# A change to a kernel

A Trainium2 kernel in raw Bass. Each change is traced through the code before it is run; then its result is given, and at the end why.

## The inputs

From the reference program:

~~~python
D_MODEL = 1024
BATCH = 1
SEQ = 512
DEPTH = 2
CHUNK = 64
N_EVEN = (DEPTH + 1) // 2
N_ODD = DEPTH // 2
LRU_WIDTH = 512
LRU_BLOCKS = 8
LRU_BLOCK = LRU_WIDTH // LRU_BLOCKS
LRU_CONV = 4
LRU_C = 8.0
SB_HEADS = 8
SB_HEAD_DIM = 64
SB_WIDTH = SB_HEADS * SB_HEAD_DIM
SB_QBLOCK = 128
EVEN_IN = 2 * LRU_WIDTH + 3 * SB_WIDTH
EVEN_MIX = LRU_WIDTH + SB_WIDTH
SW_HEADS = 16
SW_KV_HEADS = 4
SW_GROUPS = SW_HEADS // SW_KV_HEADS
SW_HEAD_DIM = 64
SW_WINDOW = 128
SW_WINDOW_CHUNKS = SW_WINDOW // CHUNK
ODD_IN = (SW_HEADS + 2 * SW_KV_HEADS) * SW_HEAD_DIM
ROPE_THETA = 10000.0
D_FF = 2816
FFN_CONV = 3
RMS_EPS = 1e-6
kernel_name = "hybrid_rglru_stickbreak_swa_convffn"
~~~

The reference program's inputs, by name, type and shape:

~~~text
x: float32 [1, 512, 1024]
positions: int32 [1, 512]
even_w_in: float32 [1, 1024, 2560]
even_conv_w: float32 [1, 4, 512]
even_conv_b: float32 [1, 512]
lru_w_a: float32 [1, 8, 64, 64]
lru_b_a: float32 [1, 8, 64]
lru_w_x: float32 [1, 8, 64, 64]
lru_b_x: float32 [1, 8, 64]
lru_lambda: float32 [1, 512]
even_w_out: float32 [1, 1024, 1024]
odd_w_qkv: float32 [1, 1024, 1536]
odd_sinks: float32 [1, 16]
odd_w_o: float32 [1, 1024, 1024]
ffn_w_up: float32 [2, 1024, 5632]
ffn_conv_w: float32 [2, 3, 5632]
ffn_conv_b: float32 [2, 5632]
ffn_w_down: float32 [2, 2816, 1024]
norm_mix_pre: float32 [2, 1024]
norm_mix_post: float32 [2, 1024]
norm_ffn_pre: float32 [2, 1024]
norm_ffn_post: float32 [2, 1024]
~~~

## The kernel

This version passes the check below. Parts that the changes do not touch are left out, as marked.

~~~python
from contextlib import ExitStack
import numpy as np
import concourse.bass as bass
from concourse import mybir
F32 = mybir.dt.float32
F32R = mybir.dt.float32r
BF16 = mybir.dt.bfloat16
I32 = mybir.dt.int32
ALU = mybir.AluOpType
ACT = mybir.ActivationFunctionType
AX = mybir.AxisListType
P = 128
T = 512
D = 1024
DT = D // P
TT = T // P
LRU = 512
LT = LRU // P
HD = 64
SB_HEADS = 8
F = 2816
FT = F // P
CHUNK = 64
NCH = T // CHUNK
KV = 4
# ... lines 26 to 28 left out
RING = 3
UK = 8
DOWN_K = [(0, 8), (8, 16), (16, FT)]
N_IN, N_OUT, N_UP, N_DOWN, N_QKV = 10, 4, FT, 4 * len(DOWN_K), 6
U_IN = 0
U_OUT = [N_IN, 0]
U_UP = [U_OUT[0] + N_OUT, 0]
U_DOWN = [U_UP[0] + N_UP, 0]
U_QKV = U_DOWN[0] + N_DOWN
U_OUT[1] = U_QKV + N_QKV
U_UP[1] = U_OUT[1] + N_OUT
# ... lines 40 to 46 stand in the diff
V_ROWSF = 4 * 2 * FT
def group_of(u):
    shift = 0
    for layer in range(2):
        if u >= U_DOWN[layer] + N_DOWN:
            shift += G_SHIFT
        elif u >= U_DOWN[layer]:
            return U_DOWN[layer] - shift + (u - U_DOWN[layer]) // len(DOWN_K)
    return u - shift
def dmas_of(u):
    for layer in range(2):
# ... lines 58 to 62 left out
def build(nc, io, out):
# ... lines 64 to 88 left out
    hx_hi = place("hx_hi", [P, DT, T], F32R)
    hx_lo = place("hx_lo", [P, DT, T], F32R)
    const = place("const", [P, 4 * P + 2], F32)
    ident, ones, tri, mask = (const[:, P * i:P * i + P] for i in range(4))
# ... lines 93 to 98 left out
    nlam = place("nlam", [P, LT], F32)
    plam = place("plam", [P, LT], F32)
# ... lines 101 to 108 left out
    sumsq = place("sumsq", [P, T], F32)
# ... lines 110 to 118 left out
    sq = [at(f"sq{b}", [P, T], F32, tmp0 + 2 * b * T * 4) for b in range(2)]
# ... lines 120 to 136 left out
    y_hi = inbig("y_hi", [P, DT, T], F32R)
    y_lo = inbig("y_lo", [P, DT, T], F32R)
    mix0 = big.at_
    assert start_end + 2 * LT * P * 4 <= mix0
    lru_a = at("lru_a", [P, LT, T], F32, big0 + LT * T * 4)
    lru_th = at("lru_th", [P, LT, T], F32, big0 + (DT + LT) * T * 4)
# ... lines 143 to 146 left out
    xc = inbig("xc", [P, LT, T], F32)
    gr = inbig("gr", [P, LT, T], F32)
    lru_r = inbig("lru_r", [P, LT, T], F32)
    lru_i = inbig("lru_i", [P, LT, T], F32)
    big.at_ = att0
    SPAN = sum(T - P * j for j in range(TT))
    OFF = [0, T, 2 * T, T + (T - P)]
    z_s = [inbig(f"z_s{b}", [P, SPAN], F32) for b in range(3)]
    sp_lo = [at(f"sp_lo{b}", [P, SPAN], F32R, big.at_ + b * SPAN * 4) for b in range(2)]
    sp = [inbig(f"sp{b}", [P, SPAN], F32) for b in range(2)]
    sp_hi = [inbig("sp_hi0", [P, SPAN], F32R), at("sp_hi1", [P, SPAN], F32R, tmp0)]
# ... lines 158 to 167 left out
    ps = es.enter_context(nc.psum_tensor("ps", [P, 8 * T], F32))
    def bank(b, n=1):
        return ps[:, T * b:T * (b + n)]
    def group_banks(g):
        return 2 * (g % 3)
# ... lines 173 to 176 left out
    w_hi_done, w_lo_done, unit_done, group_evac = (sem(n) for n in (
        "w_hi_done", "w_lo_done", "unit_done", "group_evac"))
    zeroed, consts_cast, vec_mm, vec_done, xt_mm, xt_copied = (sem(n) for n in (
        "zeroed", "consts_cast", "vec_mm", "vec_done", "xt_mm", "xt_copied"))
    hx_hi_done, hx_ready, post_t, x_new, m_copied = (sem(n) for n in (
        "hx_hi_done", "hx_ready", "post_t", "x_new", "m_copied"))
    sq_done, sum_done, ms_mm, std_done, rcol_done, diag_done, bc_mm, rbc_done = (sem(n) for n in (
        "sq_done", "sum_done", "ms_mm", "std_done", "rcol_done", "diag_done", "bc_mm", "rbc_done"))
    setup_v, setup_a = sem("setup_v"), sem("setup_a")
    xc_center, xc_tap, gate_mm, gate_act, lru_act, lru_dve = (sem(n) for n in (
        "xc_center", "xc_tap", "gate_mm", "gate_act", "lru_act", "lru_dve"))
    y_hi_done, y_ready = sem("y_hi_done"), sem("y_ready")
    z_mm, z_copied, abs_done, exp_done, ln_done, sp_done, sp_hi_done, sp_lo_done = (sem(n) for n in (
# ... lines 190 to 202 left out
    def ffn_vec(layer, what, j):
        return FFN_TAPS + V_ROWSF * layer + 2 * FT * what + j
    def gain(which, layer, i):
        c = 16 * which + 8 * layer + i
        return vec[:, c:c + 1]
    def col(c):
# ... lines 209 to 214 stand in the diff
        def slot_free(u, i=None, per=0):
            if i is not None:
                sp_.wait_ge(unit_done, i * per + (u - RING + 1))
            elif u >= RING:
                sp_.wait_ge(unit_done, u - RING + 1)
        def load(u, src, dst=None):
            s = u % RING
            sp_.dma_start(w_raw[s][:] if dst is None else dst, src).then_inc(w_loaded[s], 16)
# ... lines 223 to 227 left out
        def load_cols(u, w, c0):
            slot_free(u)
            load(u, cols(w, c0), whole(u % RING))
        w_in, w_qkv = io["even_w_in"][0], io["odd_w_qkv"][0]
# ... lines 232 to 268 left out
        for layer in range(2):
            if layer == 1:
                for j, c0 in enumerate((D, 0, 256)):
                    load_cols(U_QKV + j, w_qkv, c0)
                def swap(i):
                    for b in range(2):
                        sp_.wait_ge(rope_raw, 2 * i + b + 1)
# ... lines 276 to 299 stand in the diff
                for b in range(2):
                    load(u, cols(w_up, j * P + F * b, P), w_raw[u % RING][:, :, b, :])
            for j in range(2):
                load_up(U_UP[layer] + j, j)
            with sp_.Fori(0, 6) as i:
                for j in range(RING):
                    load_up(U_UP[layer] + 2 + j, i * RING + (2 + j), i)
# ... lines 307 to 309 left out
            with sp_.Fori(0, 4) as i:
                for c, (k0, k1) in enumerate(DOWN_K):
                    u = U_DOWN[layer] + c
                    slot_free(u, i, RING)
                    src = w_down[k0 * P:k1 * P, bass.ds(i * 256, 256)].rearrange("(k p) n -> p k n", p=P)
                    load(u, src, whole(u % RING, k1 - k0))
        ov = out[0].rearrange("(t p) d -> p t d", p=P)
        for i in range(DT):
            sp_.wait_ge(out_copied, i + 1)
            sp_.dma_start(ov[:, :, P * i:P * i + P], out_s[:, :, P * i:P * i + P]).then_inc(stored, 16)
        sp_.wait_ge(stored, 16 * DT)
    @block.gpsimd
    def _(pool):
# ... lines 323 to 336 stand in the diff
    def _(act):
        def split_hi(u, k=UK, i=None, per=RING, cnt=0):
            s = u % RING
            at_ = loaded_at(u)
            act.wait_ge(w_loaded[s], at_ if i is None else i * cnt + at_)
# ... lines 342 to 350 stand in the diff
            act.activation(std[:], bank(7)[:, 0:TT], ACT.Sqrt, scale=1.0 / D, bias=eps).then_inc(std_done, 1)
        eps = narrow[:, 9, 0:1]
        split_hi(0)
        act.wait_ge(vec_done, 1)
        for i in range(DT):
            act.wait_ge(xt_copied, i + 1)
            act.activation(hx_hi[:, i, :], x[:, i, :], ACT.Identity, scale=gain(0, 0, i)).then_inc(hx_hi_done, 1)
# ... lines 358 to 362 left out
        act.wait_ge(setup_v, 1)
        act.activation(narrow[:, 1, 0:LT], narrow[:, 0, 0:LT], ACT.Exp, scale=-1.0).then_inc(setup_a, 1)
        def sines():
            act.wait_ge(setup_v, 2)
            act.activation(sin_t[:], ang[:], ACT.Sin).then_inc(setup_a, 1)
            act.activation(cos_t[:], angc[:], ACT.Sin).then_inc(setup_a, 1)
        for u in range(N_IN):
            g = group_of(u)
            if u < 2:
                act.wait_ge(group_evac, g + 1)
                for b in range(2):
                    t = 2 * u + b
                    act.activation(xc[:, t, :], (ug, uv)[b][:], ACT.Identity, scale=col(V_CONV + 12 + t),
                                   bias=col(V_CONVB + t)).then_inc(xc_center, 1)
            if u + 2 >= 3:
# ... lines 378 to 400 stand in the diff
            if h >= 2:
                act.wait_ge(cum_mm, h - 1)
            act.activation(sp[b][:], z_s[h % 3][:], ACT.Abs).then_inc(abs_done, 1)
            act.wait_ge(abs_done, h + 1)
            act.activation(sp[b][:], sp[b][:], ACT.Exp, scale=-1.0).then_inc(exp_done, 1)
            act.wait_ge(exp_done, h + 1)
            act.activation(sp[b][:], sp[b][:], ACT.Ln, bias=1.0).then_inc(ln_done, 1)
        def sb_weights(h):
            act.wait_ge(t_done, h + 1)
            act.activation(z_s[h % 3][:], z_s[h % 3][:], ACT.Exp).then_inc(w_done, 1)
# ... lines 411 to 429 stand in the diff
            for i in range(DT):
                act.wait_ge(x_new, DT * bi + i + 1)
                act.activation(hx_hi[:, i, :], x[:, i, :], ACT.Identity, scale=gain(which, layer, i)).then_inc(hx_hi_done, 1)
                square(n + 1, i, x[:, i, :])
            split_hi(u + 2)
# ... lines 435 to 443 left out
        def m_squares(n, u, mp, b):
            if b == 0:
                act.wait_ge(m_copied, 4 * (n // 2) + mp + 1)
            else:
                act.wait_ge(group_evac, group_of(u) + 1)
            square(n, 2 * mp + b, m[:, 2 * mp + b, :])
        def ffn_up(layer, j, u, i=None):
            f = FT * layer + j
            g = group_of(u)
            act.wait_ge(scaled, f + 1)
            if i is not None or j or layer:
                act.wait_ge(prod_done, f)
            act.activation(cg[:], ug[:], ACT.Identity, scale=col(ffn_vec(layer, 2, j)), bias=col(ffn_vec(layer, 3, j))).then_inc(center, 1)
            act.wait_ge(group_evac, g + 1 if i is None else i * RING + (g + 1))
# ... lines 458 to 479 stand in the diff
                    u = U_DOWN[layer] + 3 * mp + c
                    if c == 2:
                        for b in range(2):
                            m_squares(4 * layer + 3, u, mp, b)
                    v = u + 2
                    if v < U_DOWN[layer] + N_DOWN:
                        k0, k1 = DOWN_K[(3 * mp + c + 2) % 3]
                        split_hi(v, k1 - k0)
                    elif v < N_UNITS:
                        split_hi(v)
        out_projection(0, 1)
# ... lines 491 to 499 stand in the diff
                for e in range(8):
                    if e == 0:
                        act.wait_ge(negm_done, c + 1)
                        if c >= 2:
                            act.wait_ge(pt_mm, 2 * (c - 1))
                    bk = bank(2 * (c % 2), 2).rearrange("p (e k) -> p e k", k=P)
                    act.activation(prob[c % 2][:, e, 0:kw], bk[:, e, 0:kw], ACT.Exp, bias=narrow[:, 4 * (c % 2), e:e + 1],
                                   accum_out=narrow[:, 4 * (c % 2) + 1, e:e + 1]).then_inc(p_done, 1)
                act.activation(narrow[:, 4 * (c % 2) + 2, 0:8], narrow[:, 4 * (c % 2) + 3, 0:8], ACT.Exp).then_inc(ex_done, 1)
# ... lines 509 to 527 left out
    def _(dve):
        def split_lo(u, k=UK, i=None):
            s = u % RING
            dve.wait_ge(w_hi_done, u + 1 if i is None else i * RING + (u + 1))
            dve.tensor_tensor(w_lo[s][:, 0:k], w_raw[s][:, 0:k], w_hi[s][:, 0:k], ALU.subtract).then_inc(w_lo_done, 1)
# ... lines 533 to 541 left out
        def spread(n):
            dve.wait_ge(bc_mm, n + 1)
            dve.tensor_copy(rbc[:], bank(6)).then_inc(rbc_done, 1)
# ... lines 545 to 590 left out
        def softplus_lambda():
# ... lines 592 to 603 left out
            step(dve.tensor_scalar(plam[:], q, 8.0, None, ALU.mult))
            dve.tensor_scalar(nlam[:], q, -8.0, None, ALU.mult).then_inc(setup_v, 1)
        def rotary_signs():
            dve.wait_ge(setup_a, 3)
            step(dve.tensor_scalar(sin_t[:], sin_t[:], rope_sign, None, ALU.mult))
            dve.wait_ge(sink_in, 16)
# ... lines 610 to 615 stand in the diff
            if u == 0:
                dve.wait_ge(rbc_done, 1)
            b0 = group_banks(g)
# ... lines 619 to 647 left out
            if u + 2 >= 3:
                split_lo(u + 2)
            if u == 2:
                rotary_angles()
# ... lines 652 to 674 stand in the diff
                dve.wait_ge(av_mm, h - 2)
            dve.tensor_copy(z_s[h % 3][:], bank(0, 3)[:, 0:SPAN]).then_inc(z_copied, 1)
        def sb_t(h):
            dve.wait_ge(cum_mm, h + 1)
            dve.tensor_tensor(z_s[h % 3][:], z_s[h % 3][:], bank(3, 3)[:, 0:SPAN], ALU.subtract).then_inc(t_done, 1)
        def sb_out(ti):
# ... lines 681 to 702 stand in the diff
            for b in range(2):
                dve.tensor_copy(m[:, 2 * mp + b, :], bank(pair + b)).then_inc(group_evac if b else m_copied, 1)
        def out_projection(layer, n):
            for j in range(N_OUT):
                u = U_OUT[layer] + j
                m_copy(n, u, j, group_banks(group_of(u)))
                if j > 0:
                    split_lo(u + 2)
        def residual(bi, n, which, layer, i):
            dve.scalar_tensor_tensor(out=m[:, i, :], in0=m[:, i, :], scalar=gain(which, layer, i), in1=bank(6),
                                     op0=ALU.mult, op1=ALU.mult).then_inc(post_t, 1)
            dve.wait_ge(post_t, DT * bi + i + 1)
            dve.tensor_tensor(x[:, i, :], x[:, i, :], m[:, i, :], ALU.add).then_inc(x_new, 1)
# ... lines 716 to 731 left out
        def ffn_up(layer, j, u, i=None):
            f = FT * layer + j
            g = group_of(u)
            b0 = group_banks(g)
            dve.wait_ge(unit_done, u + 1 if i is None else i * RING + (u + 1))
            if i is not None or j or layer:
                dve.wait_ge(tapped, 4 * f)
            dve.tensor_tensor(ug[:], bank(b0), rbc[:], ALU.mult).then_inc(scaled, 1)
            dve.tensor_tensor(uv[:], bank(b0 + 1), rbc[:], ALU.mult).then_inc(group_evac, 1)
            for s in (1, 2):
                for b, (src, dst) in enumerate(((ug, cg), (uv, cv))):
                    if s == 1:
                        dve.wait_ge(center, 2 * f + b + 1)
                    else:
# ... lines 746 to 768 stand in the diff
                    u = U_DOWN[layer] + 3 * mp + c
                    if c == 2:
                        m_copy(4 * layer + 3, u, mp, group_banks(group_of(u)))
# ... lines 772 to 781 left out
        def rope_finish(i, unit_):
            for b in range(2):
                dve.wait_ge(rope_sw[b], 64 * (i + 1))
                dve.tensor_tensor(rsw[b][:], rsw[b][:], sin_t[:], ALU.mult).then_inc(rope_mul, 1)
                dve.tensor_tensor(rp[b][:], rp[b][:], cos_t[:], ALU.mult).then_inc(rope_mul, 1)
            for b in range(2):
                dve.wait_ge(rope_mul, 4 * i + 2 * b + 2)
                if unit_ == "k":
                    for h in range(2):
                        hh = slice(HD * h, HD * h + HD)
                        dve.tensor_tensor(kr[hh, 2 * b + h, :], rp[b][hh, :], rsw[b][hh, :], ALU.add).then_inc(rope_done, 1)
# ... lines 793 to 799 stand in the diff
            b0 = group_banks(group_of(u))
            if last is not None:
# ... lines 802 to 808 stand in the diff
                dve.wait_ge(group_evac, group_of(u) + 1)
                dve.tensor_copy(narrow[:, 8, 0:1], rcol[:, 0:1]).then_inc(v_raw, 1)
            else:
                i, dst = pairs[k]
                dve.wait_ge(rope_done, 2 * i + 2) if i else None
                for b in range(2):
                    if k == 0:
                        dve.tensor_tensor(rp[b][:], bank(b0 + b), rbc[:], ALU.mult).then_inc(rope_raw, 1)
                    else:
                        dve.scalar_tensor_tensor(out=rp[b][:], in0=bank(b0 + b), scalar=SCALE, in1=rbc[:], op0=ALU.mult, op1=ALU.mult).then_inc(rope_raw, 1)
# ... lines 819 to 827 stand in the diff
            dve.wait_ge(s_mm, c + 1)
            bk = bank(2 * (c % 2), 2).rearrange("p (e k) -> p e k", k=P)
            if c >= 2:
                dve.wait_ge(ex_done, c - 1)
            dve.tensor_reduce(narrow[:, o, 0:8], bk[:, :, 0:kw], AX.X, ALU.max).then_inc(smax_done, 1)
            dve.wait_ge(smax_done, c + 1)
            dve.tensor_tensor(narrow[:, o, 0:8], narrow[:, o, 0:8], sink[:], ALU.max).then_inc(sw_step, 1)
            dve.wait_ge(sw_step, 4 * c + 1)
            dve.tensor_tensor(narrow[:, o + 3, 0:8], sink[:], narrow[:, o, 0:8], ALU.subtract).then_inc(sw_step, 1)
            dve.tensor_scalar(narrow[:, o, 0:8], narrow[:, o, 0:8], -1.0, None, ALU.mult).then_inc(negm_done, 1)
        def sw_norm(c):
            kw = HD if c == 0 else P
            o = 4 * (c % 2)
            dve.wait_ge(ex_done, c + 1)
            dve.tensor_tensor(narrow[:, o + 1, 0:8], narrow[:, o + 1, 0:8], narrow[:, o + 2, 0:8], ALU.add).then_inc(sw_step, 1)
            dve.wait_ge(sw_step, 4 * c + 3)
            dve.reciprocal(narrow[:, o + 1, 0:8], narrow[:, o + 1, 0:8]).then_inc(sw_step, 1)
            dve.wait_ge(sw_step, 4 * c + 4)
            pr = prob[c % 2][:, :, 0:kw]
            dve.tensor_tensor(pr, pr, narrow[:, o + 1, 0:8].unsqueeze(2).broadcast_to([P, 8, kw]), ALU.mult).then_inc(pn_done, 1)
        def sw_lo(c):
# ... lines 849 to 862 stand in the diff
        inverse_rms(7)
        dve.wait_ge(bc_mm, 8)
        for i in range(DT):
            residual(3, 7, 3, 1, i)
            if i:
                o = i - 1
                dve.wait_ge(out_mm, o + 1)
                dve.tensor_copy(out_s[:, :, P * o:P * o + P], bank(o % 4).rearrange("p (t c) -> p t c", c=P)).then_inc(out_copied, 1)
        o = DT - 1
        dve.wait_ge(out_mm, o + 1)
        dve.tensor_copy(out_s[:, :, P * o:P * o + P], bank(o % 4).rearrange("p (t c) -> p t c", c=P)).then_inc(out_copied, 1)
    @block.tensor
    def _(pe):
        def three(dst, s_hi, s_lo, r_hi, r_lo, first, last):
            pe.matmul(dst, s_hi, r_hi, start=first, stop=False)
            pe.matmul(dst, s_hi, r_lo, start=False, stop=False)
            return pe.matmul(dst, s_lo, r_hi, start=False, stop=last)
        def unit_ready(u, i=None):
            pe.wait_ge(w_lo_done, u + 1 if i is None else i * RING + (u + 1))
        def banks_free(g, i=None):
            if i is not None:
                pe.wait_ge(group_evac, i * RING + (g - 2))
            elif g >= 3:
                pe.wait_ge(group_evac, g - 2)
        def weights(u, k, b):
            s = u % RING
            return w_hi[s][:, k, b, :], w_lo[s][:, k, b, :]
        def columns(u, ks, src, b0, k_first=0, k_last=UK - 1, koff=0):
            for b in range(2):
                for k in ks:
                    last = three(bank(b0 + b), *weights(u, k, b), src[0][:, k + koff, :], src[1][:, k + koff, :],
                                 k + koff == k_first, k + koff == k_last)
            return last
        def tokens(u, b0):
            s = u % RING
            for t in range(TT):
                dst = ps[:, T * b0 + 256 * t:T * b0 + 256 * t + 256]
                tt = slice(P * t, P * t + P)
                for k in range(UK):
                    r = [w[s][:, k].rearrange("p b n -> p (b n)") for w in (w_hi, w_lo)]
                    last = three(dst, hx_hi[:, k, tt], hx_lo[:, k, tt], r[0], r[1], k == 0, k == UK - 1)
            return last
        hx = (hx_hi, hx_lo)
# ... lines 906 to 916 stand in the diff
            pe.matmul(bank(6), ones, diag[:].rearrange("p t c -> p (t c)"), start=True, stop=True).then_inc(bc_mm, 1)
        def first_two(u, ready, fill=None):
            for j in range(2):
                banks_free(group_of(u + j))
                unit_ready(u + j)
            for k in range(UK):
                ready(k)
                if fill is not None:
                    fill(k)
                for j in range(2):
                    b0 = group_banks(group_of(u + j))
                    src = y if u in U_OUT else hx
                    last = None
                    for b in range(2):
                        last = three(bank(b0 + b), *weights(u + j, k, b), src[0][:, k, :], src[1][:, k, :], k == 0, k == UK - 1)
                    if k == UK - 1:
                        last.then_inc(unit_done, 1)
        def unit(u, src, i=None):
# ... lines 935 to 941 left out
        for r, n in enumerate([V_ROWS0] + [4 * FT] * 4):
            last = pe.transpose(bank(5)[:, c:c + n], vrow[0:n, r, :], ident[0:n, 0:n])
            c += n
        last.then_inc(vec_mm, 1)
        def turn(i):
            pe.wait_ge(x_loaded[i // 2], 16)
            if i >= 2:
                pe.wait_ge(xt_copied, i - 1)
            for t in range(TT):
                last = pe.transpose(bank(6 + i % 2)[:, P * t:P * t + P], x_in[:, t, P * i:P * i + P], ident)
# ... lines 952 to 978 stand in the diff
                pe.wait_ge(xc_tap, 6 * (t // 2 + 1))
                for b in range(2):
                    if t:
                        pe.wait_ge(gate_act, 2 * t - 1 + b)
                    pe.matmul(bank(6 + b), gate_w[:, b, t, :], xc[:, t, :], start=True, stop=True).then_inc(gate_mm, 1)
        def sb_z(h):
            hh = slice(HD * (h % 2), HD * (h % 2) + HD)
            if h:
                pe.wait_ge(z_copied, h)
            for j in range(TT):
                dst = ps[:, OFF[j]:OFF[j] + T - P * j]
                pe.matmul(dst, kT[hh, h // 2, P * j:P * j + P], qT[hh, h // 2, P * j:T], start=True, stop=False)
                last = pe.matmul(dst[:, 0:P], ident_b[:], mask_b[:], start=False, stop=True)
            last.then_inc(z_mm, 1)
        def sb_cum(h):
# ... lines 994 to 996 left out
            for j in range(TT):
                for jj in range(j, TT):
                    n = T - P * jj
                    dst = ps[:, 3 * T + OFF[j] + P * (jj - j):3 * T + OFF[j] + P * (jj - j) + n]
                    for part in (sp_hi[h % 2], sp_lo[h % 2]):
                        last = pe.matmul(dst, (tri_r if jj == j else ones_r)[:], part[:, OFF[jj]:OFF[jj] + n],
                                         start=(jj == j and part is sp_hi[h % 2]), stop=(jj == TT - 1 and part is not sp_hi[h % 2]))
            last.then_inc(cum_mm, 1)
        def sb_av(h):
            ti, hh = h // 2, h % 2
            pe.wait_ge(w_done, h + 1)
            if ti >= 2 and hh == 0:
                pe.wait_ge(y_ready, 1 + ti - 1)
            for j in range(TT):
                n = T - P * j
                last = pe.matmul(bank(6 + ti % 2)[HD * hh:HD * hh + HD, P * j:T], v0[:, j, HD * h:HD * h + HD],
                                 z_s[h % 3][:, OFF[j]:OFF[j] + n], start=(j == 0), stop=(j == TT - 1))
            last.then_inc(av_mm, 1)
        pe.wait_ge(group_evac, N_IN)
        pe.wait_ge(consts_cast, 1)
        sb_z(0)
# ... lines 1018 to 1044 stand in the diff
            for j in range(2, N_OUT):
                unit(U_OUT[layer] + j, y)
        def ffn(layer, bi):
# ... lines 1048 to 1055 stand in the diff
                    unit(u0 + 2 + j, hx, i=i)
            for j in range(20, FT):
                unit(u0 + j, hx)
            g_up = group_of(U_DOWN[layer])
            for mp in range(4):
                b0 = group_banks(g_up + mp)
                banks_free(g_up + mp)
                for c, (k0, k1) in enumerate(DOWN_K):
                    u = U_DOWN[layer] + 3 * mp + c
                    unit_ready(u)
                    pe.wait_ge(g_ready, FT * layer + k1)
                    columns(u, range(k1 - k0), gg, b0, k_last=FT - 1, koff=k0).then_inc(unit_done, 1)
# ... lines 1068 to 1077 stand in the diff
            else:
                unit(u, hx)
        def sw_scores(c):
            if c >= 2:
                pe.wait_ge(ex_done, c - 1)
            kw = HD if c == 0 else P
            k0 = 0 if c == 0 else CHUNK * (c - 1)
            for e in range(8):
                kv, hh = e % KV, slice(HD * (e // KV), HD * (e // KV) + HD)
                dst = ps[:, T * 2 * (c % 2) + P * e:T * 2 * (c % 2) + P * e + kw]
                last = pe.matmul(dst, qr[hh, kv, c].rearrange("p g t -> p (g t)"), kr[hh, kv, k0:k0 + kw], start=True, stop=True)
            last.then_inc(s_mm, 1)
        def sw_turn(c):
# ... lines 1091 to 1094 left out
            for e in range(8):
                last = pe.transpose(ps[0:kw, T * 4 + P * e:T * 4 + P * e + P], prob[c % 2][:, e, 0:kw], ident)
                if e % 4 == 3:
                    last.then_inc(pt_mm, 1)
        def sw_values(c):
            pe.wait_ge(pt_copied, 2 * (c + 1))
            if c:
                pe.wait_ge(y_ready, 1 + LT + c)
            kw = HD if c == 0 else P
            v = v1[0:HD, 0] if c == 0 else (v1[:, (c - 1) // 2] if c % 2 else v1s[:, c // 2])
            for e in range(8):
                kv, h = e % KV, e // KV
                dst = bank(6)[HD * h:HD * h + HD, P * kv:P * kv + P]
                last = pe.matmul(dst, v[:, HD * kv:HD * kv + HD], probT[c % 2][0:kw, e, :], start=True, stop=True)
            last.then_inc(o_mm, 1)
        pe.wait_ge(group_evac, group_of(U_QKV + N_QKV))
        pe.wait_ge(rope_done, 12)
# ... lines 1112 to 1121 stand in the diff
        mean_square(7)
        spread(7)
        for i in range(DT):
            pe.wait_ge(x_new, 3 * DT + i + 1)
            if i >= 4:
                pe.wait_ge(out_copied, i - 3)
            for t in range(TT):
                last = pe.transpose(bank(i % 4)[:, P * t:P * t + P], x[:, i, P * t:P * t + P], ident)
            last.then_inc(out_mm, 1)
# ... lines 1131 to 1145 left out
def kernel(**inputs):
# ... lines 1147 to 1149 left out
    arrays, io = {}, {}
    for name in _INS + ["consts"]:
        a = _consts() if name == "consts" else np.ascontiguousarray(inputs[name])
        arrays[f"in_{name}"] = a
        io[name] = nc.dram_tensor(f"in_{name}", a.shape, mybir.dt.from_np(a.dtype), kind="ExternalInput").ap()
# ... lines 1155 to 1158 left out
~~~

## The check

Each version is built for the chip and then run in the instruction-level simulator with its race detector on. The run must end, and the outputs must be finite and agree with the reference within bounds. A version can fail by a data race, a semaphore race, a deadlock, NaN or inf, wrong values, a read of memory that it has not written, or a refusal by the build. The simulator fills memory that was never written with NaN and refuses most reads of bytes that still belong to an earlier tile. The race detector takes semaphore waits and drains, with what follows from them, as order. Queue order serves between TensorE's matmuls and transposes, except in the row-tile case below; on another engine it does not order a compute instruction's write after an earlier compute instruction's read, whatever the distance. It also counts as data races, when nothing orders them, two engines on one PSUM bank and 32-partition quadrant, reads included; two matmuls from different row tiles of one tiling mode into one bank and quadrant; and two Pool instructions in which different Q7 cores both read or both write the same 16 partitions, the cores being counted from each operand's start partition. A wait on an engine's compute instruction covers its earlier compute instructions. Most reads of SBUF or PSUM bytes last written under another tensor's name are refused, padding included.

## Change 1, to the kernel above

~~~diff
--- before.py
+++ after.py
@@ -40,7 +40,7 @@
 U_DOWN[1] = U_UP[1] + N_UP
 N_UNITS = U_DOWN[1] + N_DOWN
 G_SHIFT = N_DOWN - 4
-MIX_U = [U_IN, U_QKV]
+N_SUMS = DT - 3
 V_CONV = 64
 V_CONVB, V_BA, V_BX, V_LAM = V_CONV + 16, V_CONV + 20, V_CONV + 24, V_CONV + 28
 V_ROWS0 = V_LAM + 4
@@ -209,6 +209,8 @@
         return vec[:, bass.ds(c, 1)] if not isinstance(c, int) else vec[:, c:c + 1]
     def tile_(t, i):
         return t[:, bass.ds(i, 1), :].rearrange("p a t -> p (a t)") if not isinstance(i, int) else t[:, i, :]
+    def split_at(layer, u):
+        return {0: u + 3, 1: u + 3, 2: None}.get(u - U_UP[layer], u + 2)
     block = es.enter_context(nc.Block())
     @block.sync
     def _(sp_):
@@ -276,24 +278,25 @@
                         for a in range(4):
                             c = a ^ 1
                             sp_.dma_start(rsw[b][32 * a:32 * a + 32, :], rp[b][32 * c:32 * c + 32, :]).then_inc(rope_sw[b], 16)
+                load_cols(U_QKV + 3, w_qkv, 512)
                 swap(0)
-                load_cols(U_QKV + 3, w_qkv, D + KV * HD)
+                load_cols(U_QKV + 4, w_qkv, 768)
                 swap(1)
-                load_cols(U_QKV + 4, w_qkv, 512)
+                load_cols(U_QKV + 5, w_qkv, D + KV * HD)
                 swap(2)
-                load_cols(U_QKV + 5, w_qkv, 768)
                 sp_.wait_ge(rope_done, 4)
                 for kv in range(KV):
                     a, b = 64 * (kv % 2), 64 * (1 - kv % 2)
                     sp_.dma_start(kr[b:b + 64, kv, :], kr[a:a + 64, kv, :]).then_inc(k_copied, 16)
+                for i in range(3, 5):
+                    load_cols(U_OUT[layer] + i - 3, io["odd_w_o"][0], 256 * (i - 3))
+                    swap(i)
                 sp_.wait_ge(v_raw, 4)
                 sp_.dma_start(v1s[0:64, 1:TT, :], v1[64:128, 0:TT - 1, :]).then_inc(v_shift, 16)
                 sp_.dma_start(v1s[64:128, 1:TT, :], v1[0:64, 1:TT, :]).then_inc(v_shift, 16)
             w_o = (io["even_w_out"], io["odd_w_o"])[layer][0]
-            for j in range(N_OUT):
+            for j in range(2 * layer, N_OUT):
                 load_cols(U_OUT[layer] + j, w_o, 256 * j)
-                if layer == 1 and j < 2:
-                    swap(3 + j)
             w_up = io["ffn_w_up"][layer]
             def load_up(u, j, i=None):
                 slot_free(u, i, RING)
@@ -323,14 +326,14 @@
         pool.memset(vrow[:], 0.0).then_inc(zeroed, 1)
         pool.memset(gate_w[:], 0.0).then_inc(zeroed, 1)
         for n in range(8):
-            for i in range(1, DT):
+            for i in range(1, N_SUMS + 1):
                 pool.wait_ge(sq_done, DT * n + i + 1)
                 if i == 1:
                     if n:
                         pool.wait_ge(ms_mm, n)
                     ins = pool.tensor_tensor(sumsq[:], sq[0][:], sq[1][:], ALU.add)
                 else:
-                    pool.wait_ge(sum_done, (DT - 1) * n + i - 1)
+                    pool.wait_ge(sum_done, N_SUMS * n + i - 1)
                     ins = pool.tensor_tensor(sumsq[:], sumsq[:], sq[i % 2][:], ALU.add)
                 ins.then_inc(sum_done, 1)
     @block.scalar
@@ -342,9 +345,9 @@
             act.activation(w_hi[s][:, 0:k], w_raw[s][:, 0:k], ACT.Copy).then_inc(w_hi_done, 1)
         def square(n, i, src):
             if i >= 2:
-                act.wait_ge(sum_done, (DT - 1) * n + max(1, i - 2))
+                act.wait_ge(sum_done, N_SUMS * n + max(1, i - 2))
             elif n:
-                act.wait_ge(sum_done, (DT - 1) * n - (1 - i))
+                act.wait_ge(ms_mm, n)
             act.activation(sq[i % 2][:], src, ACT.Square).then_inc(sq_done, 1)
         def root(n):
             act.wait_ge(ms_mm, n + 1)
@@ -378,23 +381,26 @@
                 split_hi(u + 2)
             if u == 2:
                 sines()
-            if 4 <= u < 8:
-                t = u - 4
+            if 2 <= u < 6:
+                t = u - 2
                 for b, (dst, bias) in enumerate(((lru_r, V_BA), (lru_i, V_BX))):
                     act.wait_ge(gate_mm, 2 * t + b + 1)
                     act.activation(dst[:, t, :], bank(6 + b), ACT.Sigmoid, bias=col(bias + t)).then_inc(gate_act, 1)
-        act.wait_ge(setup_v, 3)
-        act.wait_ge(gate_act, 2 * LT)
-        for t in range(LT):
-            act.activation(lru_a[:, t, :], lru_r[:, t, :], ACT.Exp, scale=nlam[:, t:t + 1]).then_inc(lru_act, 1)
-        for t in range(LT):
-            act.activation(lru_th[:, t, :], lru_r[:, t, :], ACT.Tanh, scale=plam[:, t:t + 1]).then_inc(lru_act, 1)
-        act.wait_ge(lru_dve, 3)
-        act.activation(lru_r[:], lru_r[:], ACT.Sqrt).then_inc(lru_act, 1)
-        act.activation(gr[:], gr[:], ACT.Gelu_apprx_tanh).then_inc(lru_act, 1)
-        act.wait_ge(lru_dve, 4 + LT + 1)
-        act.activation(y_hi[:, 0:LT, :], lru_r[:], ACT.Copy).then_inc(y_hi_done, 1)
-        act.preload_act_table_set("natural_log_exp_and_others")
+            if u == 5:
+                act.wait_ge(setup_v, 3)
+                act.wait_ge(gate_act, 2 * LT)
+                for t in range(LT):
+                    act.activation(lru_a[:, t, :], lru_r[:, t, :], ACT.Exp, scale=nlam[:, t:t + 1]).then_inc(lru_act, 1)
+                for t in range(LT):
+                    act.activation(lru_th[:, t, :], lru_r[:, t, :], ACT.Tanh, scale=plam[:, t:t + 1]).then_inc(lru_act, 1)
+            if u == 6:
+                act.wait_ge(lru_dve, 3)
+                act.activation(lru_r[:], lru_r[:], ACT.Sqrt).then_inc(lru_act, 1)
+                act.activation(gr[:], gr[:], ACT.Gelu_apprx_tanh).then_inc(lru_act, 1)
+                act.preload_act_table_set("natural_log_exp_and_others")
+            if u == 7:
+                act.wait_ge(lru_dve, 4 + LT + 1)
+                act.activation(y_hi[:, 0:LT, :], lru_r[:], ACT.Copy).then_inc(y_hi_done, 1)
         def sb_softplus(h):
             b = h % 2
             act.wait_ge(z_copied, h + 1)
@@ -411,19 +417,22 @@
         def sb_out(ti):
             act.wait_ge(av_mm, 2 * ti + 2)
             act.activation(y_hi[:, LT + ti, :], bank(6 + ti % 2), ACT.Copy).then_inc(y_hi_done, 1)
-        sb_softplus(0)
-        for h in range(SB_HEADS):
+        def sb_hi(h):
             act.wait_ge(sp_done, h + 1)
             act.activation(sp_hi[h % 2][:], sp[h % 2][:], ACT.Copy).then_inc(sp_hi_done, 1)
-            if h >= 1:
-                sb_weights(h - 1)
+        sb_softplus(0)
+        sb_hi(0)
+        sb_softplus(1)
+        for h in range(SB_HEADS):
             if h + 1 < SB_HEADS:
-                sb_softplus(h + 1)
+                sb_hi(h + 1)
+            sb_weights(h)
+            if h >= 2 and h % 2 == 0:
+                sb_out(h // 2 - 1)
             if h == 1:
                 split_hi(U_OUT[0] + 2)
-            if h >= 3 and h % 2 == 1:
-                sb_out((h - 3) // 2)
-        sb_weights(SB_HEADS - 1)
+            if h + 2 < SB_HEADS:
+                sb_softplus(h + 2)
         sb_out(SB_HEADS // 2 - 1)
         def boundary(bi, n, which, layer, u):
             root(n)
@@ -458,22 +467,20 @@
             if i is not None or j or layer:
                 act.wait_ge(g_ready, f)
             act.activation(cv[:], uv[:], ACT.Identity, scale=col(ffn_vec(layer, 2, j + FT)), bias=col(ffn_vec(layer, 3, j + FT))).then_inc(center, 1)
-            v = u + 2
-            if i is not None:
+            v = split_at(layer, u)
+            if v is not None:
                 split_hi(v, i=i, cnt=32)
-            elif v != U_UP[layer] + 2:
-                split_hi(v)
             act.wait_ge(tapped, 4 * f + 3)
             act.activation(cg[:], cg[:], ACT.Gelu_apprx_tanh).then_inc(gelu_done, 1)
             act.wait_ge(prod_done, f + 1)
             act.activation(tile_(g_hi, j), cv[:], ACT.Copy).then_inc(g_hi_done, 1)
         def ffn(layer):
-            for j in range(2):
+            for j in range(3):
                 ffn_up(layer, j, U_UP[layer] + j)
             with act.Fori(0, 6) as i:
                 for j in range(RING):
-                    ffn_up(layer, i * RING + (2 + j), U_UP[layer] + 2 + j, i)
-            for j in range(20, FT):
+                    ffn_up(layer, i * RING + (3 + j), U_UP[layer] + 3 + j, i)
+            for j in range(21, FT):
                 ffn_up(layer, j, U_UP[layer] + j)
             for mp in range(4):
                 for c in range(3):
@@ -491,9 +498,9 @@
         boundary(0, 1, 2, 0, U_UP[0])
         ffn(0)
         boundary(1, 3, 0, 1, U_QKV)
-        for u in range(U_QKV, U_QKV + N_QKV):
-            if u > U_QKV:
-                split_hi(u + 2)
+        for k in range(N_QKV):
+            if k != 2:
+                split_hi(U_QKV + k + (3 if k < 2 else 2))
         for c in range(NCH + 1):
             if c < NCH:
                 kw = HD if c == 0 else P
@@ -610,6 +617,23 @@
             v = sink_row[:].rearrange("p (k g h) -> p g k h", g=2, h=2)
             for g in range(2):
                 step(dve.tensor_copy(sink[64 * g:64 * g + 64, :].rearrange("p (h k) -> p k h", h=2), v[64 * g:64 * g + 64, g]))
+        def lru_inputs():
+            dve.wait_ge(gate_act, 2 * LT)
+            dve.tensor_tensor(lru_i[:], lru_i[:], xc[:], ALU.mult).then_inc(lru_dve, 1)
+            dve.wait_ge(lru_act, 2 * LT)
+            dve.tensor_tensor(lru_r[:], lru_a[:], lru_a[:], ALU.mult).then_inc(lru_dve, 1)
+            dve.wait_ge(lru_dve, 2)
+            dve.scalar_tensor_tensor(out=lru_r[:], in0=lru_r[:], scalar=1.0, in1=lru_th[:], op0=ALU.add, op1=ALU.mult).then_inc(lru_dve, 1)
+        def lru_scan():
+            dve.wait_ge(lru_act, 2 * LT + 1)
+            dve.tensor_tensor(lru_i[:], lru_i[:], lru_r[:], ALU.mult).then_inc(lru_dve, 1)
+            dve.wait_ge(lru_dve, 4)
+            for t in range(LT):
+                dve.tensor_tensor_scan(out=xc[:, t, :], data0=lru_a[:, t, :], data1=lru_i[:, t, :], initial=0.0,
+                                       op0=ALU.mult, op1=ALU.add).then_inc(lru_dve, 1)
+            dve.wait_ge(lru_act, 2 * LT + 2)
+            dve.wait_ge(lru_dve, 4 + LT)
+            dve.tensor_tensor(lru_r[:], xc[:], gr[:], ALU.mult).then_inc(lru_dve, 1)
         for u in range(N_IN):
             g = group_of(u)
             dve.wait_ge(unit_done, u + 1)
@@ -652,23 +676,13 @@
                 softplus_lambda()
             if u == 3:
                 rotary_signs()
-        dve.wait_ge(lru_act, 2 * LT)
-        dve.tensor_tensor(lru_r[:], lru_a[:], lru_a[:], ALU.mult).then_inc(lru_dve, 1)
-        dve.tensor_tensor(lru_i[:], lru_i[:], xc[:], ALU.mult).then_inc(lru_dve, 1)
-        dve.wait_ge(lru_dve, 1)
-        dve.scalar_tensor_tensor(out=lru_r[:], in0=lru_r[:], scalar=1.0, in1=lru_th[:], op0=ALU.add, op1=ALU.mult).then_inc(lru_dve, 1)
-        dve.wait_ge(lru_act, 2 * LT + 1)
-        dve.wait_ge(lru_dve, 2)
-        dve.tensor_tensor(lru_i[:], lru_i[:], lru_r[:], ALU.mult).then_inc(lru_dve, 1)
-        dve.wait_ge(lru_dve, 4)
-        for t in range(LT):
-            dve.tensor_tensor_scan(out=xc[:, t, :], data0=lru_a[:, t, :], data1=lru_i[:, t, :], initial=0.0,
-                                   op0=ALU.mult, op1=ALU.add).then_inc(lru_dve, 1)
-        dve.wait_ge(lru_act, 2 * LT + 2)
-        dve.wait_ge(lru_dve, 4 + LT)
-        dve.tensor_tensor(lru_r[:], xc[:], gr[:], ALU.mult).then_inc(lru_dve, 1)
-        dve.wait_ge(y_hi_done, 1)
-        dve.tensor_tensor(y_lo[:, 0:LT, :], lru_r[:], y_hi[:, 0:LT, :], ALU.subtract).then_inc(y_ready, 1)
+            if u == 5:
+                lru_inputs()
+            if u == 6:
+                lru_scan()
+            if u == 7:
+                dve.wait_ge(y_hi_done, 1)
+                dve.tensor_tensor(y_lo[:, 0:LT, :], lru_r[:], y_hi[:, 0:LT, :], ALU.subtract).then_inc(y_ready, 1)
         def sb_z(h):
             dve.wait_ge(z_mm, h + 1)
             if h >= 3:
@@ -681,22 +695,28 @@
             dve.wait_ge(y_hi_done, 1 + ti + 1)
             dve.tensor_tensor(y_lo[:, LT + ti, :], bank(6 + ti % 2), y_hi[:, LT + ti, :], ALU.subtract).then_inc(y_ready, 1)
         dve.wait_ge(y_ready, 1)
+        def sb_softplus(h):
+            dve.wait_ge(ln_done, h + 1)
+            dve.scalar_tensor_tensor(out=sp[h % 2][:], in0=z_s[h % 3][:], scalar=0.0, in1=sp[h % 2][:], op0=ALU.max, op1=ALU.add).then_inc(sp_done, 1)
+        def sb_lo(h):
+            dve.wait_ge(sp_hi_done, h + 1)
+            dve.tensor_tensor(sp_lo[h % 2][:], sp[h % 2][:], sp_hi[h % 2][:], ALU.subtract).then_inc(sp_lo_done, 1)
         sb_z(0)
+        sb_z(1)
+        sb_softplus(0)
+        sb_lo(0)
         for h in range(SB_HEADS):
-            b = h % 2
-            dve.wait_ge(ln_done, h + 1)
-            dve.scalar_tensor_tensor(out=sp[b][:], in0=z_s[h % 3][:], scalar=0.0, in1=sp[b][:], op0=ALU.max, op1=ALU.add).then_inc(sp_done, 1)
-            if h >= 1:
-                sb_t(h - 1)
             if h + 1 < SB_HEADS:
-                sb_z(h + 1)
-            dve.wait_ge(sp_hi_done, h + 1)
-            dve.tensor_tensor(sp_lo[b][:], sp[b][:], sp_hi[b][:], ALU.subtract).then_inc(sp_lo_done, 1)
+                sb_softplus(h + 1)
+            sb_t(h)
+            if h + 1 < SB_HEADS:
+                sb_lo(h + 1)
+            if h + 2 < SB_HEADS:
+                sb_z(h + 2)
+            if h >= 2 and h % 2 == 0:
+                sb_out(h // 2 - 1)
             if h == 1:
                 split_lo(U_OUT[0] + 2)
-            if h >= 3 and h % 2 == 1:
-                sb_out((h - 3) // 2)
-        sb_t(SB_HEADS - 1)
         sb_out(SB_HEADS // 2 - 1)
         def m_copy(n, u, mp, pair):
             dve.wait_ge(unit_done, u + 1)
@@ -746,23 +766,21 @@
                         dve.wait_ge(tapped, 4 * f + b + 1)
                     dve.scalar_tensor_tensor(out=dst[:, s:], in0=src[:, 0:T - s], scalar=col(ffn_vec(layer, 2 - s, j + FT * b)),
                                              in1=dst[:, s:], op0=ALU.mult, op1=ALU.add).then_inc(tapped, 1)
-            v = u + 2
-            if i is not None:
+            v = split_at(layer, u)
+            if v is not None:
                 split_lo(v, i=i)
-            elif v != U_UP[layer] + 2:
-                split_lo(v)
             dve.wait_ge(gelu_done, f + 1)
             dve.wait_ge(tapped, 4 * f + 4)
             dve.tensor_tensor(cv[:], cg[:], cv[:], ALU.mult).then_inc(prod_done, 1)
             dve.wait_ge(g_hi_done, f + 1)
             dve.tensor_tensor(tile_(g_lo, j), cv[:], tile_(g_hi, j), ALU.subtract).then_inc(g_ready, 1)
         def ffn(layer):
-            for j in range(2):
+            for j in range(3):
                 ffn_up(layer, j, U_UP[layer] + j)
             with dve.Fori(0, 6) as i:
                 for j in range(RING):
-                    ffn_up(layer, i * RING + (2 + j), U_UP[layer] + 2 + j, i)
-            for j in range(20, FT):
+                    ffn_up(layer, i * RING + (3 + j), U_UP[layer] + 3 + j, i)
+            for j in range(21, FT):
                 ffn_up(layer, j, U_UP[layer] + j)
             for mp in range(4):
                 for c in range(3):
@@ -793,7 +811,7 @@
                 else:
                     chunks = [t[b][:].rearrange("p (c t) -> p c t", t=CHUNK) for t in (rp, rsw)]
                     dve.tensor_tensor(qr[:, unit_, :, b, :], chunks[0], chunks[1], ALU.add).then_inc(rope_done, 1)
-        pairs = {0: (0, "k"), 1: (1, 0), 2: (2, 1), 4: (3, 2), 5: (4, 3)}
+        pairs = {0: (0, "k"), 1: (1, 0), 2: (2, 1), 3: (3, 2), 4: (4, 3)}
         last = None
         for k in range(N_QKV):
             u = U_QKV + k
@@ -802,7 +820,7 @@
                 rope_finish(*last)
                 last = None
             dve.wait_ge(unit_done, u + 1)
-            if k == 3:
+            if k == N_QKV - 1:
                 for t in range(TT):
                     c = T * b0 + 256 * t
                     dve.tensor_scalar(v1[:, t, :], ps[:, c:c + 256], rcol[:, t:t + 1], None, ALU.mult).then_inc(v_raw if t < TT - 1 else group_evac, 1)
@@ -819,9 +837,8 @@
                 dve.wait_ge(rope_raw, 2 * i + 2)
                 dve.tensor_copy(narrow[:, 8, 0:1], rcol[:, 0:1]).then_inc(group_evac, 1)
                 last = pairs[k]
-            if k > 0:
-                split_lo(u + 2)
-        rope_finish(*last)
+            if k != 2:
+                split_lo(u + (3 if k < 2 else 2))
         def sw_max(c):
             kw = HD if c == 0 else P
             o = 4 * (c % 2)
@@ -849,14 +866,16 @@
             dve.wait_ge(y_hi_done, 1 + LT + c + 1)
             ys = slice(CHUNK * c, CHUNK * c + CHUNK)
             dve.tensor_tensor(y_lo[:, :, ys], bank(6).rearrange("p (k t) -> p k t", t=CHUNK), y_hi[:, :, ys], ALU.subtract).then_inc(y_ready, 1)
-        for c in range(NCH + 1):
-            if c < NCH:
-                sw_max(c)
-                if c == 1:
-                    split_lo(U_OUT[1] + 2)
-                sw_norm(c)
+        sw_max(0)
+        for c in range(NCH):
+            sw_norm(c)
+            if c + 1 < NCH:
+                sw_max(c + 1)
+            if c == 1:
+                split_lo(U_OUT[1] + 2)
             if c >= 1:
                 sw_lo(c - 1)
+        sw_lo(NCH - 1)
         out_projection(1, 5)
         boundary(2, 5, (1, 1), (2, 1), U_UP[1])
         ffn(1)
@@ -906,11 +925,13 @@
         y = (y_hi, y_lo)
         gg = (g_hi, g_lo)
         def mean_square(n):
-            pe.wait_ge(sum_done, (DT - 1) * (n + 1))
             if n:
                 pe.wait_ge(std_done, n)
+            pe.wait_ge(sum_done, N_SUMS * (n + 1))
+            pe.wait_ge(sq_done, DT * (n + 1))
             for t in range(TT):
-                last = pe.matmul(bank(7)[:, t:t + 1], sumsq[:, P * t:P * t + P], ones[:, 0:1], start=True, stop=True)
+                for src in (sumsq, *sq):
+                    last = pe.matmul(bank(7)[:, t:t + 1], src[:, P * t:P * t + P], ones[:, 0:1], start=src is sumsq, stop=src is sq[1])
             last.then_inc(ms_mm, 1)
         def spread(n):
             pe.wait_ge(diag_done, n + 1)
@@ -952,27 +973,25 @@
             last.then_inc(xt_mm, 1)
         turn(0)
         turn(1)
-        first_two(U_IN, lambda k: pe.wait_ge(hx_ready, k + 1), fill=lambda k: turn(k + 2) if k + 2 < DT else None)
-        mean_square(0)
-        unit_ready(2)
+        def fill_start(k):
+            if k + 2 < DT:
+                turn(k + 2)
+            if k == DT - 1:
+                pe.wait_ge(xt_copied, DT)
+                mean_square(0)
+        first_two(U_IN, lambda k: pe.wait_ge(hx_ready, k + 1), fill=fill_start)
+        spread(0)
         pe.wait_ge(vec_done, 1)
-        for b in range(2):
-            for k in range(UK):
-                last = three(bank(group_banks(2) + b), *weights(2, k, b), hx_hi[:, k, :], hx_lo[:, k, :], k == 0, k == UK - 1)
-            if b == 0:
-                pe.wait_ge(xt_copied, DT)
-                spread(0)
-        last.then_inc(unit_done, 1)
         pe.wait_ge(gates_in, 64)
-        for u in range(3, N_IN):
+        for u in range(2, N_IN):
             if u < 8:
                 unit(u, hx)
             else:
                 banks_free(group_of(u))
                 unit_ready(u)
                 tokens(u, group_banks(group_of(u))).then_inc(unit_done, 1)
-            if 4 <= u < 8:
-                t = u - 4
+            if 2 <= u < 6:
+                t = u - 2
                 if t == 0:
                     pe.wait_ge(rbc_done, 1)
                     pe.wait_ge(std_done, 1)
@@ -1018,27 +1037,16 @@
         sb_z(1)
         pe.wait_ge(gate_act, 2 * LT)
         for h in range(SB_HEADS):
-            if h >= 1:
-                sb_av(h - 1)
-            if 1 <= h and h + 1 < SB_HEADS:
-                sb_z(h + 1)
             sb_cum(h)
-        sb_av(SB_HEADS - 1)
+            if h + 2 < SB_HEADS:
+                sb_z(h + 2)
+            sb_av(h)
         def boundary(n, bi, u):
             mean_square(n)
             spread(n)
-            first_two(u, lambda k: pe.wait_ge(hx_ready, DT * (bi + 1) + k + 1))
-            mean_square(n + 1)
-        def third_unit(n, u):
-            g = group_of(u)
-            banks_free(g)
-            unit_ready(u)
-            for b in range(2):
-                for k in range(UK):
-                    last = three(bank(group_banks(g) + b), *weights(u, k, b), hx_hi[:, k, :], hx_lo[:, k, :], k == 0, k == UK - 1)
-                if b == 0:
-                    spread(n)
-            last.then_inc(unit_done, 1)
+            first_two(u, lambda k: pe.wait_ge(hx_ready, DT * (bi + 1) + k + 1),
+                      fill=lambda k: mean_square(n + 1) if k == DT - 1 else None)
+            spread(n + 1)
         def out_projection(layer):
             first_two(U_OUT[layer], (lambda k: pe.wait_ge(y_ready, 1 if k < LT else k - LT + 2)) if layer == 0 else
                       (lambda k: pe.wait_ge(y_ready, 1 + LT + NCH)))
@@ -1048,8 +1056,7 @@
             u0 = U_UP[layer]
             n = 4 * layer + 1
             boundary(n, bi, u0)
-            third_unit(n + 1, u0 + 2)
-            for j in range(3, 5):
+            for j in range(2, 5):
                 unit(u0 + j, hx)
             with pe.Fori(1, 6) as i:
                 for j in range(RING):
@@ -1068,10 +1075,9 @@
         out_projection(0)
         ffn(0, 0)
         boundary(3, 1, U_QKV)
-        third_unit(4, U_QKV + 2)
-        for k in range(3, N_QKV):
+        for k in range(2, N_QKV):
             u = U_QKV + k
-            if k == 3:
+            if k == N_QKV - 1:
                 banks_free(group_of(u))
                 unit_ready(u)
                 tokens(u, group_banks(group_of(u))).then_inc(unit_done, 1)
@@ -1112,10 +1118,11 @@
         pe.wait_ge(k_copied, 64)
         pe.wait_ge(v_shift, 32)
         sw_scores(0)
+        sw_scores(1)
         for c in range(NCH):
-            if c + 1 < NCH:
-                sw_scores(c + 1)
             sw_turn(c)
+            if c + 2 < NCH:
+                sw_scores(c + 2)
             sw_values(c)
         out_projection(1)
         ffn(1, 2)
~~~

### Trace

1. The diff, in order.
- `MIX_U` goes; `N_SUMS = DT - 3` = 5.
- `split_at` gives the weight unit to split during FFN unit u.
- Sync: the QKV load order changes (q2, q3, v last), the first two `U_OUT[1]` loads move between swaps, and `w_o` starts at `2 * layer`.
- Pool: 5 sums per norm (`sumsq`, `sq`, `sum_done`).
- ACT: `square` waits; gates at u 2 to 5; LRU work at u 5, 6, 7; stick-breaking reordered; FFN peels 3 units, then `Fori(0, 6)`, then 21; QKV splits.
- DVE: the same parts, plus `sw_max` one chunk ahead.
- PE: `mean_square` over `sumsq, *sq` (bank 7), `spread` moved (bank 6), gates (banks 6, 7), stick-breaking, no `third_unit`, score order.

2. Norm sums. For n=0, Pool forms sq0+sq1, then adds squares 2 to 5, so `sum_done` reaches 5. Squares 6 and 7 stay in `sq[0]` and `sq[1]`, and PE adds all three sources. Can square 7 overwrite square 5 too early? It waits for 5n+5, the sum that read square 5. Square 6 waits for 5n+4. Squares 0 and 1 of the next n wait for `ms_mm >= n`, after PE's reads. Each column group in bank 7 finishes before the next `start`, so clearing the bits harms nothing. PE waits for both `sum_done` and `sq_done`. This closes.

3. Start and gates. `mean_square(0)` writes bank 7 after `xt_copied` 8. At u=2, gate t=0 waits for `rbc_done` 1, `std_done` 1 and `xc_tap` 6; t=2 at u=4 waits for 12, given by DVE's u=1. ACT takes t=0 at u=2 after `sines`, whose `setup_v` 2 comes from DVE's u=2, which needs unit 2. No cycle is visible. `gates_in` is now awaited before unit 2; where its DMAs are issued is left out, so nothing is claimed there.

4. LRU. DVE gives `lru_dve` 1 (lru_i*xc, after `gate_act` 8), 2 (a*a, after `lru_act` 8), 3. ACT's Sqrt waits for 3; DVE's scan block waits for `lru_act` 9, then gives 4, scans 5 to 8, and product 9. ACT's copy waits for 4+4+1 = 9. The splits at u=6 and u=7 precede those waits and need only `unit_done` 6 and 7. The unit that writes `gr` is in left-out lines. The printed counts close.

5. Stick-breaking. PE runs cum(0), z(2), av(0), cum(1), z(3), av(1). DVE's z(3) overwrites `z_s[0]` after `av_mm` 1. ACT's softplus(2) overwrites `sp[0]` after `cum_mm` 1. av(0) needs `w_done` 1, which needs `t_done` 1, which needs cum(0) and softplus(1), both already reachable. Middle trip, h=4: av(4) writes bank 6 after `y_ready` 2, given by DVE's `sb_out(0)` at h=2. Last: `sb_out(3)` waits for `av_mm` 8. This closes.

6. FFN splitting; can the rolled loop reach a unit of another kind? On ACT the peeled units, offsets 0, 1, 2 from u0 = `U_UP[0]`, split u0+3, u0+4 and nothing. The loop runs `ffn_up(layer, i * RING + (3 + j), U_UP[layer] + 3 + j, i)` for i = 0..5, with `v = u + 2`:
- i=0: splits u0+5, u0+6, u0+7;
- i=3: splits u0+14, u0+15, u0+16;
- i=5: splits u0+20, u0+21, u0+22.
FT is 22, so u0+22 is `U_DOWN[0]`, a down unit. Before the change the loop covered units u0+2 to u0+19 and its last split was u0+21, an up unit.

7. What does that split wait for? `split_hi(v, i=i, cnt=32)` waits for `w_loaded[s] >= i * cnt + at_`, with `at_ = loaded_at(u0+7)`. Call that A, the slot's count once u0+7 has landed: an i=0 wait must mean that, or unit u0+7 would be split before its data. At i=5 the wait is A + 160.
The slot's later units are u0+10, 13, 16, 19 and 22. An up unit makes two DMAs (`for b in range(2): load(...)`), hence 32; the four give 128. The down unit makes one, `load(u, src, whole(u % RING, k1 - k0))`, hence 16. The slot stands at A + 144 when the data of u0+22 has landed, and the wait asks for 160.

8. Can a later DMA supply the missing 16? The next load in this slot is u0+25, the down loop's i=1, c=0. Its `slot_free(u, i, RING)` waits for `unit_done >= 3 + (U_DOWN[0] - 2)` = U_DOWN[0]+1, so unit u0+22 must be finished. PE runs that unit only after `unit_ready(u)`, `w_lo_done >= u + 1`. DVE's `split_lo` for it waits for `w_hi_done >= i * RING + (u + 1)` = 15 + u0+8 = u0+23, which only the stalled ACT copy gives. The circle is ACT on sync's DMA, sync on PE, PE on DVE, DVE on ACT.
The stall also precedes ACT's Gelu of FFN tile 20, so `g_ready` stops at 20 and the third slice of every down group, needing 22, is unreachable. Nothing else increments `w_loaded[s]` meanwhile: u0+23 and u0+24 use the other two slots.

9. QKV and attention, briefly. Splits go k=0: +3, 1: +4, 3: +5, 4: `U_OUT`, 5: `U_OUT`+1, with no gap. The load of +5 waits for `unit_done` +3 and precedes `swap(2)`, which DVE needs only at k=3. DVE finishes rope 4 at the start of k=5, so the removed last `rope_finish` leaves no gap. `sw_step` runs max(0) 1,2, norm(0) 3,4, max(1) 5,6, as its waits expect. `sw_scores(c+2)` waits for `ex_done` c+1 before reusing its banks. All close, but layer 0's FFN comes before them.

10. Weighing. The circle of steps 6 to 8 does not depend on timing: the rolled wait assumes 32 per trip, and the last trip lands on a unit that adds 16. It is met in `ffn(0)` at i=5, j=2, before any output is stored, and no data race or wrong value was found ahead of it. The run is expected to stop there with the engines waiting on each other.

Verdict before the run: it deadlocks (chance of passing: 3 in 100).

### Result

The version deadlocked.

~~~text
DeadlockException: Deadlock detected!
simulate(): machine quiescent with 7 timeline(s) still parked — deadlock:
  Core 0: ACT waits for SP, SP waits for PE, PE waits for DVE, DVE waits for ACT.
  The program has branches, so an instruction said to be still to come may never run.
  Core 0: ACT is stuck at I-1058 (Activation, kernel.py:345): w_loaded0 (Sem109) is 320 and must be >= 336. SP I-264 (DMACopy, kernel.py:224) adds 16 on each pass of its loop, and SP is stuck in that loop at I-7474; 9 more instructions would add to it.
  Core 0: SP is stuck at I-7474 (FusedRegOps, just before kernel.py:224): unit_done (Sem114) is 36 and must be >= 37. PE I-4934 (Matmult, kernel.py:898) would add 1, but comes 48 instructions after I-4886, where PE is stuck; 43 more instructions would add to it.
  Core 0: PE is stuck at I-4886 (EventSemaphore, just before kernel.py:896): w_lo_done (Sem113) is 36 and must be >= 37. DVE I-2161 (TensorTensor, kernel.py:539) adds 1 on each pass of its loop, and DVE is stuck in that loop at I-2301; 42 more instructions would add to it.
  Core 0: DVE is stuck at I-2301 (TensorTensor, kernel.py:539): w_hi_done (Sem112) is 36 and must be >= 37. ACT I-954 (Activation, kernel.py:345) adds 1 on each pass of its loop, and ACT is stuck in that loop at I-1058; 42 more instructions would add to it.
  Core 0: PL is stuck at I-534 (EventSemaphore, just before kernel.py:334): sq_done (Sem127) is 24 and must be >= 26. ACT I-1093 (Activation, kernel.py:351) would add 1, but comes 17 instructions after I-1058, where ACT is stuck; 39 more instructions would add to it.
~~~

## Trying a fix

Steps 6 to 8 found it: ACT at I-1058 needs `w_loaded0` 336, step 7's A + 160; 320 is A + 144. SP, PE and DVE complete step 8's circle at counts 36. Only ACT's sixth trip must be unrolled, because DVE counts one per unit.

~~~diff
--- before.py
+++ after.py
@@ -478,8 +478,8 @@
             for j in range(3):
                 ffn_up(layer, j, U_UP[layer] + j)
-            with act.Fori(0, 6) as i:
+            with act.Fori(0, 5) as i:
                 for j in range(RING):
                     ffn_up(layer, i * RING + (3 + j), U_UP[layer] + 3 + j, i)
-            for j in range(21, FT):
+            for j in range(18, FT):
                 ffn_up(layer, j, U_UP[layer] + j)
             for mp in range(4):
~~~

ACT's loop now covers tiles 3 to 17 and splits offsets 5 to 19, all up units of 32. Tiles 18 to 21 split 20 to 23 with fixed counts from `loaded_at`, so offset 22 waits for 320. DVE's rolled wait, one per unit, stays right. The remaining risk is a second fault in the QKV, attention or layer 1 code, which has not yet run; their printed counts close, so passing is likely. Chance of passing: 88 in 100.

The patched version passed the check.

The run confirms that unrolling ACT's last trip removes the deadlock, and the code behind it then passes too; it was not run on a chip. The patch cures the fault: the wait for the down unit is now the count its DMAs give. It gives up only the rolled form of three tiles. The forecast's "offset 22 waits for 320" is layer 0's count. DVE's rolled sixth trip needs no mending. The body of `loaded_at` is left out, so that its fixed counts for offsets 20 to 23 are right rests on the pass and not on printed lines.

## Why change 1 failed

The rule comes from the code: the rolled threshold `i * cnt + at_` is the true count on every trip only if each trip adds `cnt` to the slot's semaphore. Where a trip adds less, the wait still ends if a later DMA that does not depend on it makes up the rest; by step 8 there is none here. `cnt=32` states the amount of an up unit's two DMAs, and before the change the loop's earlier start kept every rolled split on up units. Peeling one more unit moved the last rolled split from offset 21, the last up unit, to offset 22, the first down unit.

A chip would hang too: the semaphore can never reach the count, and the Trainium skill's "Debugging Trainium Hangs" names unsatisfiable semaphore waits as a cause of hangs (not run).

The trace in hindsight. The forecast before the run of the change was right, and steps 6 to 8 decided it. Step 7 inferred the left-out `loaded_at` from what the wait must mean, and the message's figures bear that out. Steps 3 and 4 rested partly on left-out lines: who gives `setup_v` 2, and which unit writes `gr`. The pass of the patched version supports the simulator side of the orders closed in steps 2 to 5 and 9. The trace named no second fault, and none showed.

To carry over. When a rolled loop is shifted and its prefetch looks ahead, work out the units that its first and last trips reach, and check that each unit in that range adds the semaphore amount that the loop's multiplier assumes. If one adds less, check whether a later increment that does not depend on the wait makes up the rest; if one adds more, check whether the later waits can pass too early.
